# A trunk of attention, mLSTM and two gated feed-forward layers

A Trainium2 kernel in Tile, and a series of changes to it. Each change is traced through the code, then its result is given.

The kernel runs an attention layer, a feed-forward layer, an mLSTM layer and a second feed-forward layer on 256 rows of width 2048, with the residual kept in SBUF as `x`. `Stream` loads each weight chunk into a raw `w` tile, splits it into a high and a low part in an `hl` tile, and TensorE forms products from these parts into the PSUM pools `mmp` (two slots) and `psp` (four slots). In the feed-forward layers, `_ffn_plan` interleaves steps of the generators `up`, `quads` and `down`, each step taking one `hl` tile (only `down_end`, the kernel's last `down`, takes all of its own in one step), while `Weave` issues side work such as `finish` and `sums` between the matmuls. Semaphores derived from each tile's reads and writes order the engines, and a pool slot passes on when the last access of its tile is done.

## The inputs

The reference program's inputs, by name, type and shape:

~~~text
x: float32 [1, 256, 2048]
norm_mix: float32 [2, 2048]
norm_ffn: float32 [2, 2048]
w_in_ab: float32 [1, 2048, 3072]
pool_w: float32 [1, 4, 128, 128]
pool_scale: float32 [1, 512]
q_norm: float32 [1, 128]
k_norm: float32 [1, 128]
w_out_ab: float32 [1, 2048, 2048]
w_in_c: float32 [1, 2048, 8224]
b_gate_c: float32 [1, 32]
h_norm_c: float32 [1, 2048]
w_out_c: float32 [1, 2048, 2048]
w_up: float32 [2, 2048, 11264]
conv_w: float32 [2, 3, 11264]
conv_b: float32 [2, 11264]
w_down: float32 [2, 5632, 2048]
~~~

## The kernel

This version passes the check below. Parts that the changes do not touch are left out, as marked.

~~~python
from contextlib import ExitStack
import numpy as np
import concourse.bass as bass
import concourse.tile as tile
from concourse import mybir
from concourse._compat import with_exitstack
F32 = mybir.dt.float32
F32R = mybir.dt.float32r
AF = mybir.ActivationFunctionType
ALU = mybir.AluOpType
AX = mybir.AxisListType
PSUM = bass.MemoryType.PSUM
P = 128
D = 2048
S = 256
KT = D // P
GRID_W = 64
THETA = 10000.0
EPS = 1e-6
HD = 128
HEADS = 12
KVH = 4
GROUP = HEADS // KVH
WINDOWS = (2, 4, 8, 16)
MH = 8
MD = 256
DFF = 5632
FT = DFF // P
FCH = [4, 8, 8, 8, 8, 8]
CH = 8
NEG = -1.0e30
NGATE = 96 + 8
WARM = 5
ATT_PARTS = [[4 + h for h in range(8)], [0, 1, 2, 3], [4 + h for h in range(8, 12)]]
ML_PARTS = [list(range(12)), list(range(12, 16))]
NG = 4 * KT
NB = D // 512
C_ID = 0
C_ONE = C_ID + P
C_CONV = C_ONE + P
C_PSC = C_CONV + 2 * 88 * 4
C_HN = C_PSC + 4
NC_ALL = C_HN + 16
A_QN = 0
A_COS = A_QN + 512
A_PW = A_COS + 512
A_INV = A_PW + 512
NC_ATT = A_INV + 1024
M_MSK = 0
M_BG = M_MSK + 512
NC_ML = M_BG + 1
class Stream:
    def __init__(self, nc, wpool, spool, srcs, load_ahead, split_ahead):
        self.nc, self.wpool, self.spool, self.srcs = nc, wpool, spool, srcs
        self.la, self.sa = load_ahead, split_ahead
        self.w, self.hl = {}, {}
        self.n_load = self.n_split = self.at = 0
        self.more = None
    def home(self, i, raw):
        if self.more is None or i >= self.more[2]:
            return self.wpool if raw else self.spool
        return ((self.wpool if i % 7 < 6 else self.more[0]) if raw else
                (self.spool if i % 5 < 4 else self.more[1]))
    def load(self, pieces=1):
        i = self.n_load
        src = self.srcs[i]
        kind, src, plus = src if isinstance(src, tuple) else ("plain", src, None)
        width = src.shape[-1]
        n = width // pieces
        w = self.home(i, True).tile([P, CH * P], F32, tag="w", name=f"w{i}")
        for c in range(0, width, n):
            self.nc.sync.dma_start(w[:, c : c + n], src[:, c : c + n])
        if plus is not None:
            self.nc.gpsimd.dma_start(w[:, :width], plus, accum_op=ALU.add)
        self.w[i] = w, n, width, kind
        self.n_load += 1
    def split(self, then=None):
        i = self.n_split
        w, n, width, kind = self.w.pop(i)
        hl = self.home(i, False).tile([P, 2, CH * P], F32R, tag="hl", name=f"hl{i}")
# ... lines 81 to 85 left out
        for c in range(0, width, n):
            (self.nc.vector.tensor_copy if i + c == 0 else self.nc.scalar.copy)(hl[:, 0, c : c + n], w[:, c : c + n])
            self.nc.vector.tensor_sub(hl[:, 1, c : c + n], w[:, c : c + n], hl[:, 0, c : c + n].bitcast(F32))
            then and then(c // n)
        self.hl[i] = hl
        self.n_split += 1
    def ahead(self, i, split=None):
        n = len(self.srcs)
        while self.n_load < min(n, i + self.la + 1):
            if self.n_load >= self.n_split + self.la - self.sa + 1:
                self.split()
            self.load()
        while self.n_split < min(n, i + (self.sa if split is None else split) + 1):
            self.split()
    def next(self):
        i = self.at
        self.ahead(i)
        self.at += 1
        return self.hl.pop(i)
class Weave:
    def __init__(self):
        self.t, self.q = 0.0, []
        self.free = {"pr": 2, "pt": 2, "qt": 2}
    def add(self, gen, delay=0.0):
        self.q.append([self.t + delay, gen])
    def wait(self, ready):
        while not ready():
            yield None
    def take(self, tag):
        yield from self.wait(lambda: self.free[tag])
        self.free[tag] -= 1
    def _run(self, e):
        try:
            d = next(e[1])
        except StopIteration:
            self.q.remove(e)
            return True
        e[0] = self.t + (d or 0.0)
        return d is not None
    def tick(self, dt):
        self.t += dt
        for e in list(self.q):
            if e[0] <= self.t and self._run(e):
                break
    def until(self, done):
        while not done():
            ran = False
            for e in sorted(self.q, key=lambda e: e[0]):
                self.t = max(self.t, e[0])
                ran = self._run(e)
                if ran:
                    break
            assert ran, "no task can run"
@with_exitstack
def trunk(ctx: ExitStack, tc: tile.TileContext, gx, xT, xn, call, catt, cml, weights, out):
    nc = tc.nc
    v, a, g, pe = nc.vector, nc.scalar, nc.gpsimd, nc.tensor
    def pool(name, bufs, **kw):
        return ctx.enter_context(tc.tile_pool(name=name, bufs=bufs, **kw))
    cp = pool("const", 1)
    xp = pool("xres", 1)
    actp = pool("act", 1)
    wp = pool("wraw", 6)
    sp = pool("wsplit", 4)
    smp = pool("small", 2)
    sm1 = pool("small1", 1)
    dram = pool("nd", 2, space=bass.MemoryType.DRAM)
    mmp = pool("mm", 2, space=PSUM)
    psp = pool("ps", 4, space=PSUM)
    cst = cp.tile([P, NC_ALL], F32, tag="call", name="cst")
    gcol = cp.tile([P, NG], F32, tag="gcol", name="gcol")
    a_x = actp.tile([P, KT, S], F32, tag="B1", name="xT")
    x = xp.tile([P, 2, D], F32, tag="x", name="x")
    st = Stream(nc, wp, sp, weights, 5, 2)
    gx0 = actp.tile([P, NG + 2 * S], F32, tag="B0", name="gx0")
    ctx.enter_context(tc.manual_schedule(engines={mybir.EngineType.PE}))
# ... lines 162 to 165 left out
    nc.scalar.dma_start(a_x[:, 2:4, :], xT[:, 0:2, :])
    st.load(2)
    st.load(2)
    for i in range(2, 8):
        nc.sync.dma_start(a_x[:, 2 * i : 2 * i + 2, :], xT[:, 2 * i - 2 : 2 * i, :])
        st.n_load < 5 and st.load()
    wv = Weave()
    ident = cst[:, C_ID : C_ID + P]
    ones = cst[:, C_ONE : C_ONE + P]
    def gain(n, k):
        c = n * KT + k
        return gcol[:, c : c + 1]
    def mm(out_, lhsT, rhs, start, stop):
        pe.matmul(out_, lhsT, rhs, start=start, stop=stop, skip_group_check=True)
    def rsqrt(ss, n, scale, name):
        t = smp.tile([P, n], F32, tag=f"rv{n}", name=f"rv_{name}")
        v.tensor_scalar(t, ss, scale, EPS, ALU.mult, ALU.add)
        y = smp.tile([P, n], F32, tag=f"ry{n}", name=f"ry_{name}")
        g.tensor_tensor(y, t, mhalf[:, :n], ALU.pow)
        e = smp.tile([P, n], F32, tag=f"re{n}", name=f"re_{name}")
        v.tensor_mul(e, y, y)
        v.tensor_mul(e, e, t)
        v.tensor_scalar(e, e, -0.5, 1.5, ALU.mult, ALU.add)
        v.tensor_mul(e, e, y)
        return e
    mhalf = cp.tile([P, 8], F32, tag="mhalf", name="mhalf")
# ... lines 192 to 194 left out
    wps = psp.tile([P, 512], F32, tag="ps", name="wps")
    wact = smp.tile([P, 8], F32, tag="qss", name="wact")
# ... lines 197 to 199 left out
    class Norm:
        def __init__(self, n):
            self.n = n
            self.xx = actp.tile([P, KT, 2, S], F32R, tag="A", name=f"xx{n}")
            self.ss = smp.tile([P, 2, NB], F32, tag="nss", name=f"nss{n}")
            self.blocks, self.R, self.rcol = 0, None, None
        def at(self, k):
            wv.until(lambda: self.blocks > k // 4)
            return self.xx[:, k]
        def add(self, b):
            self.squares(b)
            wv.add(self.block(b), 3.0)
        def block(self, b):
            for k in (4 * b, 4 * b + 2):
                tr = psp.tile([P, 2, S], F32, tag="ps", name=f"xt{self.n}_{k}")
                for j in range(2):
                    for t in range(2):
                        c = (k + j) * P
                        pe.transpose(tr[:, j, t * P : t * P + P], x[:, t, c : c + P], ident)
                for j in range(2):
                    self.parts(k + j, tr[:, j])
                if k == 4 * b:
                    yield 0.5
            self.blocks += 1
        def parts(self, j, src):
            self.high(j, src, gain(self.n, j))
            self.low(j, src, gain(self.n, j))
        def high(self, j, src, gn):
            a.activation(self.xx[:, j, 0, :], src, AF.Copy, scale=gn)
        def low(self, j, src, gn):
            v.scalar_tensor_tensor(
                self.xx[:, j, 1, :], src, gn,
                self.xx[:, j, 0, :].bitcast(F32), ALU.mult, ALU.subtract)
        def squares(self, b):
            for t in range(2):
                sq = sm1.tile([P, 512], F32, tag="sq", name=f"sq{self.n}_{b}{t}")
                a.activation(sq, x[:, t, b * 512 : b * 512 + 512], AF.Square, accum_out=self.ss[:, t, b : b + 1])
        def finish(self):
            n = self.n
            yield from wv.wait(lambda: self.blocks == NB)
            s2 = smp.tile([P, 2], F32, tag="nsum", name=f"nsum{n}")
            v.tensor_reduce(s2, self.ss, AX.X, ALU.add)
            self.rcol = rsqrt(s2, 2, 1.0 / D, f"n{n}")
            yield 2.5
            if n % 2 == 0:
                rr = dram.tile([2, P], F32, tag="rr", name=f"rr{n}")
                g.dma_start(rr.rearrange("t p -> p t"), self.rcol)
                R = sm1.tile([P, S], F32, tag="R", name=f"R{n}")
                g.dma_start(R.rearrange("p (t q) -> p t q", t=2), rr.unsqueeze(0).to_broadcast([P, 2, P]))
                self.R = R
                return
            dg = sm1.tile([P, 2, P], F32, tag="dg", name=f"dg{n}")
            for t in range(2):
                v.tensor_scalar_mul(dg[:, t, :], ident, self.rcol[:, t : t + 1])
            yield 1.0
            pr = psp.tile([P, 512], F32, tag="ps", name=f"npr{n}")
            mm(pr[:, 0:S], ones, dg.rearrange("p a b -> p (a b)"), True, True)
            R = sm1.tile([P, S], F32, tag="R", name=f"R{n}")
            v.tensor_copy(R, pr[:, 0:S])
            self.R = R
    def stat_group(act, kts, name):
        ps = mmp.tile([P, 2, 2, S], F32, tag="mm", name=name)
        stat_part(ps, act, kts, True, True)
        return ps
    def stat_part(ps, act, kts, first, last):
        n = len(kts)
        hl = None
        for i, k in enumerate(kts):
            if i % 4 == 0:
                hl = st.next()
            src = act(k)
            c = (i % 4) * 2 * P
            for m in range(2):
                mm(ps[:, m].rearrange("p a b -> p (a b)"), hl[:, 0, c + m * P : c + m * P + P],
                   src.rearrange("p a b -> p (a b)"), first and i == 0, False)
            for m in range(2):
                mm(ps[:, m, 1, :], hl[:, 1, c + m * P : c + m * P + P], src[:, 0, :], False,
                   last and i == n - 1)
            wv.tick(0.645)
    def mov_part(ps, act, kts, first, last):
        n = len(kts)
        hl = None
        for i, k in enumerate(kts):
            if i % 2 == 0:
                hl = st.next()
            src, c = act(k), i % 2 * 512
            wh, wl = hl[:, 0, c : c + 512], hl[:, 1, c : c + 512]
# ... lines 287 to 292 left out
    def mov_group(act, name, width=512, before=None, after=None):
        ps = mmp.tile([P, 2, 512 if width > 256 else width], F32, tag="mm", name=name)
# ... lines 295 to 312 left out
    def gather(tp, ps, name):
        tb = tp.tile([P, 2, S], F32, tag="tb", name=f"tb_{name}")
        a.copy(tb, ps[:, :, 1, :])
        v.tensor_add(tb, ps[:, :, 0, :], tb)
        return tb
    def bc(ap, n):
        return ap.unsqueeze(1).to_broadcast([ap.shape[0], n, ap.shape[1]])
    def residual(ps, b, eng=None):
        for t in range(2):
            xs = x[:, t, b * 512 : b * 512 + 512]
            v.tensor_add(xs, xs, ps[:, t])
    def out_proj(cat, norm, name, parts, ready):
        pss = [mmp.tile([P, 2, 512], F32, tag="mm", name=f"op{name}_{i}") for i in range(2)]
# ... lines 326 to 329 left out
        for b in range(NB):
            if b >= 2:
                ps = mmp.tile([P, 2, 512], F32, tag="mm", name=f"op{name}_{b}")
# ... lines 333 to 337 left out
    def attention_layer(norm, nxt):
        with ExitStack() as es:
            def lp(name, bufs):
                return es.enter_context(tc.tile_pool(name=name, bufs=bufs, reuse_waits="tile"))
            kp, tp, t1p = lp("att_c", 1), lp("att_t", 2), lp("att_1", 1)
            catb = []
            def cat(k):
                return catb[k // 8][:, k % 8]
            tab = kp.tile([P, 4, 2, P], F32, tag="tab", name="tab")
            def block(ps, ti, dst, name):
                rot = tp.tile([P, 2, 512], F32, tag="rot", name=f"rot_{name}")
                ss = smp.tile([P, 8], F32, tag="qss", name=f"qss_{name}")
                sq = sm1.tile([P, 512], F32, tag="sq", name=f"hsq_{name}")[:, :P]
# ... lines 351 to 354 left out
                for t in range(2):
                    t2 = t1p.tile([P, 512], F32, tag=f"qt2{t}", name=f"qt2_{name}{t}")
# ... lines 357 to 366 left out
                def scales():
                    s3 = ss.rearrange("p (t h) -> p t h", t=2)
                    rc = norm.rcol.unsqueeze(2).to_broadcast([P, 2, 4])
                    for _ in range(2):
                        v.tensor_mul(s3, s3, rc)
                    rq = rsqrt(ss, 8, 1.0 / HD, f"q{name}")
                    r3 = rq.rearrange("p (t h) -> p t h", t=2)
                    v.tensor_mul(r3, r3, rc)
                    return rq
# ... lines 376 to 386 left out
                for h2 in range(2):
                    if name != "k":
                        yield from wv.take("qt")
                    tr = psp.tile([P, 2, S], F32, tag="ps", name=f"tr_{name}{h2}")
# ... lines 391 to 403 left out
            def head(h, qt, hh, kt, vt, rq):
                yield from wv.take("pr")
                kv = h // GROUP
                sc = psp.tile([P, 2, S], F32, tag="ps", name=f"sc{h}")
# ... lines 408 to 413 left out
                mx = smp.tile([P, 2], F32, tag="mx", name=f"mx{h}")
# ... lines 415 to 417 left out
                pr = tp.tile([P, 2, S], F32, tag="pr", name=f"pr{h}")
                sm = smp.tile([P, 2], F32, tag="sm", name=f"sm{h}")
# ... lines 420 to 430 left out
                tr = psp.tile([P, 2, S], F32, tag="ps", name=f"ptr{h}")
# ... lines 432 to 434 left out
                pt = tp.tile([P, 2, 2, S], F32R, tag="pt", name=f"pt{h}")
# ... lines 436 to 440 left out
                ov = psp.tile([P, 2, S], F32, tag="ps", name=f"ov{h}")
# ... lines 442 to 450 left out
                done.add(h)
            def xx(k):
                return norm.xx[:, k]
            def ahead(k):
                if k + 3 < KT:
                    norm.parts(k + 2, a_x[:, k + 2])
                    norm.parts(k + 3, a_x[:, k + 3])
            def x_in(b):
                nc.sync.dma_start(x[:, :, b * 512 : b * 512 + 512], xn[:, :, b * 512 : b * 512 + 512])
            def squares(k):
                if k < 4:
                    x_in(k // 2 + 2)
                if 2 <= k < 10:
                    norm.squares(k // 2 - 1)
                if k == 8:
                    norm.blocks = NB
                if k == 10:
                    nc.sync.dma_start(cst[:, C_CONV:], call[:, C_CONV:])
            def tables(k):
                if k == 6:
                    nc.sync.dma_start(kc, catt[:, :A_PW])
                    nc.sync.dma_start(cst[:, :C_CONV], call[:, :C_CONV])
                if k >= 12:
                    x_in(k // 2 - 6)
                if k == 14:
                    for i in range(4):
                        gn = kc[:, A_QN + i * P : A_QN + (i + 1) * P]
                        tr = kc[:, A_COS + (i % 2) * 2 * P : A_COS + (i % 2 + 1) * 2 * P]
                        v.tensor_mul(tab[:, i], tr.rearrange("p (t d) -> p t d", t=2), bc(gn, 2))
            done = set()
            kt = kp.tile([P, 2, 4, S], F32R, tag="kt", name="kt")
            vt = kp.tile([P, 2, 2, 512], F32R, tag="vt", name="vt")
            def k_block(ps):
                yield from block(ps, 2, lambda h2: kt[:, :, 2 * h2 : 2 * h2 + 2, :], "k")
            def q_block(ps, qb, gap):
                yield from wv.wait(lambda: qb == 0 or f"q{qb - 1}" in done)
                qt = []
                def dst(i):
                    qt.append(tp.tile([P, 2, 2, S], F32R, tag="qt", name=f"qt{qb}{i}"))
                    return qt[i]
                rq = yield from block(ps, 0, dst, f"q{qb}")
                rs = smp.tile([P, 8], F32, tag="rs", name=f"rs{qb}")
# ... lines 493 to 497 left out
            def pool_group(ps, g2):
                if g2 == 0:
                    pw = tp.tile([P, 4, P], F32, tag="rot", name="pw")
                    a.dma_start(pw.rearrange("p g d -> p (g d)"), catt[:, A_PW : A_PW + 512])
                    inv = tp.tile([P, 4, S], F32, tag="rot", name="inv")
# ... lines 503 to 508 left out
                pad = tp.tile([P, 2, S + 16], F32, tag="q0", name=f"pad{g2}")
                for j in range(2):
# ... lines 511 to 518 left out
                    while n < w:
                        nx = t1p.tile([P, S + 16], F32, tag=(f"w{j}", f"qt2{j}")[n.bit_length() % 2],
# ... lines 521 to 529 left out
                py = psp.tile([P, 2, S], F32, tag="ps", name=f"py{g2}")
# ... lines 531 to 539 left out
            kc = tp.tile([P, A_PW], F32, tag="rot", name="katt")
# ... lines 541 to 543 left out
            def then(j):
                norm.low(*srcs[j])
                if j == 0:
                    norm.high(*srcs[1])
# ... lines 548 to 552 left out
            catb.extend(actp.tile([P, 8, 2, S], F32R, tag=f"B{i}", name=f"cat{i}") for i in range(2))
# ... lines 554 to 559 left out
            vf = tp.tile([P, 2, 512], F32, tag="rot", name="vf")
# ... lines 561 to 564 left out
            def v_done():
                yield 2.5
                done.add("v")
# ... lines 568 to 571 left out
            for g2 in range(2):
                wv.add(pool_group(stat_group(xx, list(range(KT)), f"pool{g2}"), g2))
            need = [set(range(8)), {"pool0", "pool1"}, set(range(8, 12))]
            def ready(i):
                wv.until(lambda: need[i] <= done)
            out_proj(cat, nxt, "0", ATT_PARTS, ready)
    def mlstm_layer(norm, nxt):
        with ExitStack() as es:
            def lp(name, bufs):
                return es.enter_context(tc.tile_pool(name=name, bufs=bufs, reuse_waits="tile"))
            kp, tp, t1p = lp("ml_c", 1), lp("ml_t", 2), lp("ml_1", 1)
            kc = kp.tile([P, NC_ML], F32, tag="kc", name="kml")
            a.dma_start(kc, cml)
            catb = [actp.tile([P, 8, 2, S], F32R, tag=f"B{i}", name=f"mcat{i}") for i in range(2)]
            def cat(k):
                return catb[k // 8][:, k % 8]
            def xx(k):
                return norm.at(k)
            gd = es.enter_context(tc.tile_pool(name="ml_d", bufs=1, space=bass.MemoryType.DRAM)).tile(
                [40, S], F32, tag="gd", name="gd")
            gate = []
            def gates(ps):
                gn = t1p.tile([P, 2, P], F32, tag="arg", name="gn")
                g.memset(gn, 0.0)
                for t in range(2):
                    a.activation(gn[:, t].rearrange("p (c h) -> p c h", c=4)[:, :, :MH],
                                 ps[:, t, MD : MD + 32].rearrange("p (c h) -> p c h", c=4),
                                 AF.Copy, scale=norm.rcol[:, t : t + 1])
                yield 3.0
                tr = psp.tile([P, S], F32, tag="ps", name="gtr")[:NGATE]
                for t in range(2):
                    pe.transpose(tr[:, t * P : t * P + P], gn[:, t, :NGATE], ident)
                pre = kp.tile([NGATE, S], F32, tag="pre", name="pre")
                v.tensor_scalar_add(pre, tr, kc[:NGATE, M_BG : M_BG + 1])
                ra = t1p.tile([40, 4, S], F32, tag="og", name="rows_a")
                rb = t1p.tile([40, 4, S], F32, tag="at", name="rows_b")
                la, le, ll, B, gg, M, E, on = (r[:, j, :] for r in (ra, rb) for j in range(4))
                f = gg
                a.copy(f, pre[64:104, :])
                a.activation(la, f, AF.Abs)
                a.activation(le, la, AF.Exp, scale=-1.0)
                a.activation(le, le, AF.Ln, bias=1.0)
                v.scalar_tensor_tensor(ll, f, 0.0, le, ALU.min, ALU.subtract)
# ... lines 615 to 624 left out
                gr = kp.tile([40, S], F32, tag="gr", name="gr")
# ... lines 626 to 628 left out
                cols = psp.tile([P, 2, 2, 40], F32, tag="ps", name="cols")
# ... lines 630 to 634 left out
                mc = kp.tile([P, 2, 8, 2, 2], F32, tag="mc", name="mc")
# ... lines 636 to 640 left out
            def scaled(ps, name, scale):
                u = gather(tp, ps, name)
                v.scalar_tensor_tensor(u, u, scale, bc(norm.R, 2), ALU.mult, ALU.mult)
                r = tp.tile([P, 2, 2, S], F32R, tag=name[0] + "hl", name=f"hl_{name}")
                a.copy(r[:, 0], u)
                v.tensor_sub(r[:, 1], u, r[:, 0].bitcast(F32))
                return r
# ... lines 648 to 653 left out
            def head(h, q, kk, vt, hh):
                yield from wv.wait(lambda: gate)
                gr, mc = gate
                G = t1p.tile([P, 2, S], F32, tag="G", name=f"G{h}")
# ... lines 658 to 660 left out
                arg = t1p.tile([P, 6 * P], F32, tag="arg", name=f"arg{h}")
# ... lines 662 to 666 left out
                qk = psp.tile([P, 2, S], F32, tag="ps", name=f"qk{h}")
# ... lines 668 to 673 left out
                den = smp.tile([P, 4], F32, tag="den", name=f"den{h}")
# ... lines 675 to 677 left out
                r = smp.tile([P, 4], F32, tag="denr", name=f"denr{h}")
# ... lines 679 to 681 left out
                A = t1p.tile([P, 2, S], F32, tag="Amat", name=f"A{h}")
# ... lines 683 to 688 left out
                tr = psp.tile([P, 2, S], F32, tag="ps", name=f"atr{h}")
# ... lines 690 to 692 left out
                at = t1p.tile([P, 2, 2, S], F32R, tag="at", name=f"at{h}")
                a.copy(at[:, 0], tr)
                v.tensor_sub(at[:, 1], tr, at[:, 0].bitcast(F32))
                yield 3.2
                av = psp.tile([P, 2, MD], F32, tag="ps", name=f"av{h}")
                for t in range(2):
                    for s_ in range(2):
                        a_h, a_l = (at[:, i, s_, t * P : t * P + P] for i in range(2))
                        vh, vl = (vt[:, i, s_, hh * MD : hh * MD + MD] for i in range(2))
                        mm(av[:, t, :], a_h, vh, t == 0 and s_ == 0, False)
                        mm(av[:, t, :], a_h, vl, False, False)
                        mm(av[:, t, :], a_l, vh, False, t == 1 and s_ == 1)
                ss = smp.tile([P, 2], F32, tag="hss", name=f"hss{h}")
                hn = tp.tile([P, 2, MD], F32, tag="hn", name=f"hn{h}")
# ... lines 707 to 712 left out
            def gated(ps, heads):
                og = t1p.tile([P, 2, len(heads) * MD], F32, tag="og", name=f"og{heads[0]}")
# ... lines 715 to 717 left out
                for i, h in enumerate(heads):
# ... lines 719 to 727 left out
                    tr = psp.tile([P, 2, S], F32, tag="ps", name=f"htr{h}")
# ... lines 729 to 740 left out
            for hp in range(MH // 2):
                vf = t1p.tile([P, 2, 512], F32, tag="vf", name=f"mvf{hp}")
                for c, n in ((0, MD + 32), (MD, MD)) if hp == 0 else ((0, 512),):
                    ps = mov_group(xx, f"mv{hp}_{c}", n)
                    if hp + c == 0:
                        wv.until(lambda: norm.rcol is not None)
                        wv.add(gates(ps))
                    n = min(n, 512 if hp else MD)
                    for t in range(2):
                        a.activation(vf[:, t, c : c + n], ps[:, t, :n], AF.Copy, scale=norm.rcol[:, t : t + 1])
                vt = t1p.tile([P, 2, 2, 512], F32R, tag="vt", name=f"mvt{hp}")
                a.copy(vt[:, 0], vf)
                v.tensor_sub(vt[:, 1], vf, vt[:, 0].bitcast(F32))
                if hp == 0:
                    nrcol = kp.tile([P, 2], F32, tag="nrcol", name="nrcol")
                    v.tensor_scalar_mul(nrcol, norm.rcol, -1.0)
                for hh in range(2):
                    h = 2 * hp + hh
                    q = scaled(stat_group(xx, list(range(KT)), f"mq{h}"), f"q{h}", MD ** -0.5)
                    kk = scaled(stat_group(xx, list(range(KT)), f"mk{h}"), f"k{h}", 1.0)
                    wv.add(head(h, q, kk, vt, hh))
                wv.add(gated(mov_group(xx, f"mo{hp}"), [2 * hp, 2 * hp + 1]))
            def ready(i):
                wv.until(lambda: set(range(6 + 2 * i)) <= done)
            out_proj(cat, nxt, "1", ML_PARTS, ready)
    def ffn_layer(layer, norm, nxt):
        with ExitStack() as es:
            def lp(name, bufs):
                return es.enter_context(tc.tile_pool(name=name, bufs=bufs, reuse_waits="tile"))
            tp = lp(f"ff{layer}", 2)
            xsp = cp1 = lp(f"fs{layer}", 1)
            def cw(tl, j):
                c = C_CONV + layer * 88 * 4 + tl * 4 + j
                return cst[:, c : c + 1]
            def xx(k):
                return norm.at(k)
            def tail(u, f, gt, i):
                y = tp.tile([P, 2, S], F32, tag="y", name=f"y{layer}_{f}")
                for j in range(2):
                    tl = f + j * FT
                    a.activation(y[:, j, :], u[:, j, :], AF.Identity, scale=cw(tl, 1), bias=cw(tl, 3))
                    v.scalar_tensor_tensor(y[:, j, 1:S], u[:, j, 0 : S - 1], cw(tl, 0), y[:, j, 1:S],
                                           ALU.mult, ALU.add)
                    v.scalar_tensor_tensor(y[:, j, 0 : S - 1], u[:, j, 1:S], cw(tl, 2), y[:, j, 0 : S - 1],
                                           ALU.mult, ALU.add)
                s_ = y[:, 0, :]
                a.activation(s_, s_, AF.Silu)
                v.tensor_mul(s_, s_, y[:, 1, :])
                a.copy(gt[:, i, 0, :], s_)
                v.tensor_sub(gt[:, i, 1, :], s_, gt[:, i, 0, :].bitcast(F32))
            def up(f, gt, i):
                ps = mmp.tile([P, 2, 2, S], F32, tag="mm", name=f"up{layer}_{f}")
                for q in range(KT // 4):
                    stat_part(ps, xx, list(range(4 * q, 4 * q + 4)), q == 0, q == KT // 4 - 1)
                    if q < KT // 4 - 1:
                        yield
                wv.until(lambda: norm.R is not None)
                u = gather(tp, ps, f"up{layer}_{f}")
                v.tensor_mul(u, u, bc(norm.R, 2))
                tail(u, f, gt, i)
            def sums():
                vv = actp.tile([P, 2, KT // 2, S], F32, tag="B1", name=f"v{layer}")
                for h in range(2):
                    ks = slice(8 * h, 8 * h + 8)
                    v.tensor_add(vv[:, 0], norm.xx[:, ks, 0, :].bitcast(F32), norm.xx[:, ks, 1, :].bitcast(F32))
                    yield 5.0
                    q = vv[:, 0].rearrange("p (a k) (t c) -> p a k t c", k=2, t=2)
                    a11, a21, a12, a22 = (q[:, :, k, t, :] for k in range(2) for t in range(2))
                    raw = vv[:, 1].rearrange("p k s -> p (k s)").rearrange("p (j a c) -> p j a c", j=4, a=4)
                    s1, s2, s3, s4 = (raw[:, j] for j in range(4))
                    v.tensor_sub(s1, a21, a22)
                    v.tensor_add(s3, a11, a21)
                    yield 3.0
                    v.scalar_tensor_tensor(s2, s1, -1.0, a11, ALU.mult, ALU.subtract)
                    v.tensor_sub(s4, s3, a12)
                    v.tensor_sub(s4, s4, a22)
                    yield 4.0
                    for j in range(4):
                        hi, lo = (sx[:, j, 4 * h : 4 * h + 4, i, :] for i in range(2))
                        a.copy(hi, raw[:, j])
                        v.tensor_sub(lo, raw[:, j], hi.bitcast(F32))
                        yield 2.0
            def product(bank, act, w, c, first, last):
                (xh, xl), (wh, wl) = act, (w[:, j, c : c + 512] for j in range(2))
                mm(bank, xh, wh, first, False)
                mm(bank, xh, wl, False, False)
                mm(bank, xl, wh, False, last)
                wv.tick(0.68)
            def block_of(k, t):
                return [norm.xx[:, k, j, t * P : t * P + P] for j in range(2)]
            def sum_of(j, p):
                return [sx[:, j, p, i, :] for i in range(2)]
            def quads(fs, gt, i0, name):
                banks = {}
                m = KT // 2
                for p in range(m):
                    ends = p == 0, p == m - 1
                    for k in range(3):
                        hl = st.next()
                        if p == 0:
                            if k == 0:
                                two = mmp.tile([P, 2, 512], F32, tag="mm", name=f"p13_{name}")
                                banks[1], banks[3] = two[:, 0], two[:, 1]
                            else:
                                for j in ((5, 7), (6, 4))[k - 1]:
                                    banks[j] = psp.tile([P, 512], F32, tag="ps", name=f"p{j}_{name}")
# ... lines 847 to 850 left out
                        if p == m - 1 and k == 0:
                            c12 = cp1.tile([P, 512], F32, tag="c12", name=f"c12_{name}")
                            a.copy(c12, banks[1])
                        if p == m - 1 and k == 2:
                            c12, c21, c22 = decode(banks, c12, name)
                            wv.add(finish(c12, c22, fs[2:], gt, i0 + 2, name), 7.0)
                        yield
                for p in range(0, m, 2):
                    hl = st.next()
                    for n in range(2):
                        product(banks[1], block_of(2 * (p + n) + 1, 0), hl, n * 512, False, p + n == m - 1)
                    if p == m - 2:
                        c11 = cp1.tile([P, 512], F32, tag="c11", name=f"c11_{name}")
                        a.activation(c11, banks[1], AF.Copy, scale=norm.rcol[:, 0:1])
                        wv.add(finish(c11, c21, fs[:2], gt, i0, name), 4.0)
                    yield
            def decode(banks, c12, name):
                r1 = norm.rcol[:, 1:2]
                c21 = cp1.tile([P, 512], F32, tag="c21", name=f"c21_{name}")
                c22 = cp1.tile([P, 512], F32, tag="c22", name=f"c22_{name}")
                v.tensor_add(c12, c12, banks[6])
                v.tensor_add(c21, c12, banks[7])
                a.activation(c21, c21, AF.Copy, scale=r1)
                a.activation(c12, c12, AF.Copy, scale=n0)
                v.scalar_tensor_tensor(c12, banks[3], n0, c12, ALU.mult, ALU.add)
                v.scalar_tensor_tensor(c12, banks[5], n0, c12, ALU.mult, ALU.add)
                v.scalar_tensor_tensor(c22, banks[5], r1, c21, ALU.mult, ALU.add)
                v.scalar_tensor_tensor(c21, banks[4], r1, c21, ALU.mult, ALU.subtract)
                return c12, c21, c22
            def finish(top, bottom, fs, gt, i0, name):
                for n, f in enumerate(fs):
                    tr = psp.tile([P, 2, S], F32, tag="ps", name=f"tr{layer}_{f}")
                    for j in range(2):
                        for t, src in enumerate((top, bottom)):
                            c = (2 * j + n) * P
                            pe.transpose(tr[:, j, t * P : t * P + P], src[:, c : c + P], ident)
                    u = tp.tile([P, 2, S], F32, tag="tb", name=f"tb_{layer}_{f}")
                    a.copy(u, tr)
                    tail(u, f, gt, i0 + n)
                    yield 2.5
            def down_end(gt, b, kts):
                parts = [(0, 0, 512), (1, 0, 512)]
                pss = [psp.tile([P, 512], F32, tag="ps", name=f"end{i}") for i in range(2)]
                n = len(kts)
                def terms(i, k, hl):
                    t, c0, c1 = parts[i]
                    ps = pss[i][:, : c1 - c0]
                    wh, wl = (hl[:, j, k % 2 * 512 + c0 : k % 2 * 512 + c1] for j in range(2))
                    xh, xl = (gt[:, k, j, t * P : t * P + P] for j in range(2))
                    mm(ps, xh, wh, k == kts[0], False)
                    mm(ps, xh, wl, False, False)
                    mm(ps, xl, wh, False, k == kts[-1])
                for k in kts[:-2]:
                    if k % 2 == 0:
                        hl = st.next()
                    for i in range(2):
                        terms(i, k, hl)
                hl = st.next()
                for i, (t, c0, c1) in enumerate(parts):
                    for k in kts[-2:]:
# ... lines 911 to 914 left out
            def down(c, gt, b):
                kts = list(range(FCH[c]))
                last = c == len(FCH) - 1
                if last and nxt is None and b == NB - 1:
                    down_end(gt, b, kts)
                    return
                ps = mmp.tile([P, 2, 512], F32, tag="mm", name=f"dn{layer}_{c}_{b}")
                for k in range(0, len(kts), 2):
                    mov_part(ps, lambda k: gt[:, k], kts[k : k + 2], k == 0, k == len(kts) - 2)
                    if k < len(kts) - 2:
                        yield
                residual(ps, b)
                if last and nxt is None:
                    nc.sync.dma_start(out[:, :, b * 512 : b * 512 + 512], x[:, :, b * 512 : b * 512 + 512])
                elif last:
                    nxt.add(b)
                yield
            wv.add(norm.finish(), 4.0)
            sx = xsp.tile([P, 4, KT // 2, 2, P], F32R, tag="sx", name=f"sx{layer}")
            n0 = xsp.tile([P, 1], F32, tag="n0", name=f"n0_{layer}")
            def sums_ready():
                yield from wv.wait(lambda: norm.R is not None)
                v.tensor_scalar_mul(n0, norm.rcol[:, 0:1], -1.0)
                yield from sums()
            wv.add(sums_ready(), 8.0)
            st.la, st.sa, st.more = 7, 3, (lp(f"fw{layer}", 1), lp(f"fh{layer}", 1), st.at + len(_ffn_plan()))
            gts, run = {}, {}
            for step in _ffn_plan():
                kind, c = step[:2]
                if kind != "d" and c not in gts:
                    gts[c] = actp.tile([P, 8, 2, S], F32R, tag=f"B{c % 2}", name=f"g{layer}_{c}")
                key = step[:3]
                if key not in run:
                    f0 = sum(FCH[:c])
                    run[key] = (up(f0 + step[2], gts[c], step[2]) if kind == "n" else
                                down(c, gts[c], step[2]) if kind == "d" else
                                quads([f0 + 4 + j for j in range(4)], gts[c], 4, f"{layer}_{c}"))
                next(run[key], None)
            for e in run.values():
                assert next(e, None) is None
            st.la, st.sa, st.more = 5, 2, None
    norms = [Norm(0), None]
    norms[1] = Norm(1)
    attention_layer(norms[0], norms[1])
    norms.append(Norm(2))
    ffn_layer(0, norms[1], norms[2])
    norms.append(Norm(3))
    mlstm_layer(norms[2], norms[3])
    ffn_layer(1, norms[3], None)
def _stat(w, kts):
    k = len(kts)
    t = w.reshape(k, P, 2, P)[:, :, :, :]
    return t.reshape(k // 4, 4, P, 2, P).transpose(0, 2, 1, 3, 4).reshape(k // 4, P, CH * P)
def _mov(w):
    return w.reshape(-1, 2, P, 512).transpose(0, 2, 1, 3).reshape(-1, P, CH * P)
def _out_chunks(w, parts):
    t = w.reshape(KT, P, D)
    def some(kts, c):
        return _mov(t[kts][:, :, c : c + 512].reshape(len(kts) * P, 512))
    out = [some(kts, c) for kts in parts for c in (0, 512)]
    return np.concatenate(out + [some(sum(parts, []), c) for c in range(1024, D, 512)])
def _att_chunks(w_in, w_out):
    pool_w, q_w = 512, HEADS * HD
    cols = [pool_w + q_w, pool_w, pool_w + q_w + 512, pool_w + 512, pool_w + 1024]
    a = [_mov(w_in[:, c : c + 512]) for c in cols]
    a += [_stat(w_in[:, c : c + 256], range(KT)) for c in (0, 256)]
    return np.concatenate(a), _out_chunks(w_out, ATT_PARTS)
def _ml_chunks(w_in, w_out):
    a = []
    for hp in range(MH // 2):
        c = 2 * D + hp * 512
        a.append(_mov(w_in[:, c : c + 512]) if hp else _stat(w_in[:, c + MD : c + 512], range(KT)))
        for h in (2 * hp, 2 * hp + 1):
            for part in (0, 1):
                c = part * D + h * MD
                a.append(_stat(w_in[:, c : c + 256], range(KT)))
        wo = w_in[:, 3 * D + hp * 512 : 3 * D + hp * 512 + 512]
        a.append(_mov(wo))
    return np.concatenate(a), _out_chunks(w_out, ML_PARTS)
def _up_chunks(w):
    t = w.reshape(KT // 4, 4, P, 2, FT, P)
    return np.ascontiguousarray(t.transpose(4, 0, 2, 1, 3, 5)).reshape(FT * (KT // 4), P, CH * P)
def _down_chunks(w):
    out, k0 = [], 0
    for n in FCH:
        rows = w[k0 * P : (k0 + n) * P]
        out += [_mov(rows[:, c : c + 512]) for c in range(0, D, 512)]
        k0 += n
    return np.concatenate(out)
def _ffn_plan():
    plan = []
    for c, n in enumerate(FCH):
        whole = n - 4 if c else n
        fill = [("n", c, i) for i in range(whole)]
        if c:
            down = [("d", c - 1, b) for b in range(NB)]
            fill = fill[:2] + down[:1] + fill[2:3] + down[1:2] + fill[3:] + down[2:]
        slots = []
        for e in fill:
            slots += [e] * (4 if e[0] == "n" else FCH[e[1]] // 2)
        if not c:
            plan += slots
            continue
        m, late = KT // 2, c == len(FCH) - 1
        here = [[] for _ in slots]
        if c > 1:
            for k in range(4):
                here[k + 1].append(("s", c - 1, 0))
        first, end = (0, len(slots)) if c == 1 else (8, len(slots)) if not late else (6, 24)
        for k in range(3 * m):
            here[first + k * (end - first) // (3 * m)].append(("s", c, 0))
        if late:
            for k in range(4):
                here[end + k].append(("s", c, 0))
        for e, extra in zip(slots, here):
            plan += [e] + extra
    for b in range(NB):
        plan += [("d", len(FCH) - 1, b)] * (FCH[-1] // 2)
    return plan
def _quad_chunks(w):
    out = []
    for c in range(1, len(FCH)):
        f = sum(FCH[:c]) + FCH[c] - 4
        t = w.reshape(KT // 2, 2, P, 2, FT, P)[:, :, :, :, f : f + 4]
        t = t.reshape(KT // 2, 2, P, 2, 2, 2, P).transpose(0, 1, 4, 2, 3, 5, 6).reshape(KT // 2, 2, 2, P, 512)
        b11, b12, b21, b22 = (t[:, k, n] for k in range(2) for n in range(2))
        def two(l, r):
            return np.concatenate([l, r], axis=2)
        out.append(np.stack([two(b11, b22), two(b12, b12), two(b22, b21)], axis=1))
        out.append(two(b21[0::2], b21[1::2])[:, None])
    n = len(FCH) - 1
    return (np.ascontiguousarray(np.concatenate(out[0::2]).reshape(n, KT // 2, 3, P, CH * P)),
            np.ascontiguousarray(np.concatenate(out[1::2]).reshape(n, KT // 4, P, CH * P)))
def _ffn_order(up, dn, qm, qe):
    pos, seq = {}, []
    d0 = [sum(FCH[:c]) // 2 * NB for c in range(len(FCH))]
    for step in _ffn_plan():
        kind, c, i = step
        n = pos.get(step, 0)
# ... lines 1054 to 1058 left out
        elif n < 3 * (KT // 2):
            p, k = n // 3, n % 3
            w = [qm[c - 1, p, j] for j in range(3)]
            seq.append((w[0], ("one", w[1], w[0]), ("two", w[2], None))[k])
        else:
            seq.append(qe[c - 1, n - 3 * (KT // 2)])
    return seq
def _constants():
    rows = S // GRID_W
    row = np.repeat(np.arange(rows), GRID_W).astype(np.float32)
    col = np.tile(np.arange(GRID_W), rows).astype(np.float32)
# ... lines 1070 to 1074 left out
    sign = np.tile(np.repeat(np.array([-1.0, 1.0], np.float32), 32), 2)
# ... lines 1076 to 1087 left out
def kernel(**inputs):
# ... lines 1089 to 1093 left out
    def per_part(vec):
        return vec.reshape(-1, P).T
# ... lines 1096 to 1105 left out
    def rolled(vec):
        return vec.reshape(2, 2, 32)[:, ::-1].reshape(HD)
    def rep(vec):
        return np.broadcast_to(vec.reshape(1, -1), (P, vec.size))
# ... lines 1110 to 1135 left out
    t = {k: nc.dram_tensor(f"in_{k}", val.shape, F32, kind="ExternalInput").ap() for k, val in arrays.items()}
    o = nc.dram_tensor("out", (P, 2, D), F32, kind="ExternalOutput").ap()
    def chunks(name):
        return [t[name][j] for j in range(arrays[name].shape[0])]
    def ffn(l):
        return _ffn_order(chunks(f"up{l}"), chunks(f"dn{l}"), t[f"qm{l}"], t[f"qe{l}"])
# ... lines 1142 to 1150 left out
~~~

## The check

Each version is built for the chip and then run in the instruction-level simulator with its race detector on. The run must end, and the outputs must be finite and agree with the reference within bounds. A version can fail by a data race (a PSUM bank conflict among them), a semaphore race, a deadlock, NaN or inf, wrong values, a read of memory that it has not written, or a refusal by the build. The simulator fills memory that was never written with NaN and refuses most reads of bytes that still belong to an earlier tile. Tile gives a tile its slot at its first write; tiles of one tag take their slots in the order in which the code first writes them, while other ready work may be reordered; a deadlock over slots is found when the kernel is built.

## Change 1, to the kernel above

~~~diff
--- before.py
+++ after.py
@@ -865,9 +865,11 @@
                         wv.add(finish(c11, c21, fs[:2], gt, i0, name), 4.0)
                     yield
             def decode(banks, c12, name):
-                r1 = norm.rcol[:, 1:2]
-                c21 = cp1.tile([P, 512], F32, tag="c21", name=f"c21_{name}")
-                c22 = cp1.tile([P, 512], F32, tag="c22", name=f"c22_{name}")
+                r0, r1 = norm.rcol[:, 0:1], norm.rcol[:, 1:2]
+                c21 = tp.tile([P, 512], F32, tag="c21", name=f"c21_{name}")
+                c22 = tp.tile([P, 512], F32, tag="c22", name=f"c22_{name}")
+                n0 = smp.tile([P, 1], F32, tag="n0", name=f"n0_{name}")
+                a.mul(n0, r0, -1.0)
                 v.tensor_add(c12, c12, banks[6])
                 v.tensor_add(c21, c12, banks[7])
                 a.activation(c21, c21, AF.Copy, scale=r1)
@@ -931,13 +933,11 @@
                 yield
             wv.add(norm.finish(), 4.0)
             sx = xsp.tile([P, 4, KT // 2, 2, P], F32R, tag="sx", name=f"sx{layer}")
-            n0 = xsp.tile([P, 1], F32, tag="n0", name=f"n0_{layer}")
             def sums_ready():
                 yield from wv.wait(lambda: norm.R is not None)
-                v.tensor_scalar_mul(n0, norm.rcol[:, 0:1], -1.0)
                 yield from sums()
             wv.add(sums_ready(), 8.0)
-            st.la, st.sa, st.more = 7, 3, (lp(f"fw{layer}", 1), lp(f"fh{layer}", 1), st.at + len(_ffn_plan()))
+            st.la, st.sa = 7, 3
             gts, run = {}, {}
             for step in _ffn_plan():
                 kind, c = step[:2]
@@ -952,7 +952,7 @@
                 next(run[key], None)
             for e in run.values():
                 assert next(e, None) is None
-            st.la, st.sa, st.more = 5, 2, None
+            st.la, st.sa = 5, 2
     norms = [Norm(0), None]
     norms[1] = Norm(1)
     attention_layer(norms[0], norms[1])
~~~

The change drops `st.more` while keeping `st.la` 7 and `st.sa` 3, moves `c21` and `c22` to `tp`, and computes `n0` inside `decode`. Two things are to be checked: whether six `wp` and four `sp` slots hold every `w` and `hl` tile live at once, and whether the local `n0` equals `-norm.rcol[:, 0:1]` before each of its reads.

With `self.more is None`, `home` always returns `self.wpool` or `self.spool`. Before load i, `ahead` tests `self.n_load >= self.n_split + self.la - self.sa + 1`, a distance of 7 - 3 + 1 = 5, and splits one tile if it is met. At most i-4 to i are then unsplit, five tiles; with the `w` of a `"one"` chunk, which stays live until the split of its `"two"` chunk, at most six are live, for six slots. `next` for chunk i splits through i+3, whose `hl` takes the slot of i-1. The code issues each chunk's matmuls before it takes the next chunk, so those of i-1 come first. The dropped pools held 4 and 8 KiB per partition; the second slots of `c21` and `c22` take 2 KiB each.

The assignment in `decode` makes `n0` local. `a.mul(n0, r0, -1.0)` precedes its three reads, the `scale=n0` activation and the products with `banks[3]` and `banks[5]`, and tracked dependencies order them. `norm.rcol` exists: chunk 0's `up` steps wait for `norm.R`, which `Norm.finish` sets after `rcol`. Both places hold.

Verdict: it passes the check.

Result: the version passed the check.

## Change 2, to the kernel above

~~~diff
--- before.py
+++ after.py
@@ -792,8 +792,7 @@
                 ps = mmp.tile([P, 2, 2, S], F32, tag="mm", name=f"up{layer}_{f}")
                 for q in range(KT // 4):
                     stat_part(ps, xx, list(range(4 * q, 4 * q + 4)), q == 0, q == KT // 4 - 1)
-                    if q < KT // 4 - 1:
-                        yield
+                    yield
                 wv.until(lambda: norm.R is not None)
                 u = gather(tp, ps, f"up{layer}_{f}")
                 v.tensor_mul(u, u, bc(norm.R, 2))
~~~

The change makes `up` yield after every `stat_part` call, the last one included. Two things are to be checked: whether `_ffn_plan` resumes each `up` often enough for `gather` and `tail` to write `gt` before `down` reads it, and whether each `up`'s `ps` in `mmp` is read and released before a later `mm` tile needs its slot.

`KT // 4` is 4, so `up` calls `stat_part` four times, and `_ffn_plan` lists each `("n", c, i)` four times. With four yields, the fourth `next(run[key], None)` stops before `gather`. `gather` and `tail` are issued only by `for e in run.values():`, after the whole plan. `down` of chunk 0 lies inside the plan, so it reads `gt` before any write. That fault would show in a run; slots are settled earlier, at the build.

`mmp` has two slots of tag `mm`. The first two `up` tiles of chunk 0 take both, and the third needs one. The first is released only once its `gather` has read `ps`. That `gather` writes a `tb` tile of `tp`, and chunk 1's `finish` writes tiles of that tag earlier in the code. `finish` transposes `c12`, a copy of `banks[1]`, which lies in the `mm` tile of `quads`, first written after the third `up` tile. So the third `up` waits for `gather`, `gather` for `finish`, `finish` for `quads`, and `quads` for the third `up`. The circle closes and the build deadlocks.

Verdict: it deadlocks.

Result: the version deadlocked.

~~~text
DeadlockException: Deadlock detected!
Tile hl94_2709 (needed by I-2710, InstTensorCopy from kernel.py::87) is waiting for a slot of tag 'hl' of pool 'fh0' (bufs=1); all of that tag's slots are held by hl89_2594.
Tile w104_2845 (needed by I-2846, InstDMACopy from kernel.py::72) is waiting for a slot of tag 'w' of pool 'fw0' (bufs=1); all of that tag's slots are held by w97_2684.
Tile up0_2_2637 (needed by I-2643, InstMatmult from kernel.py::179) is waiting for a slot of tag 'mm' of pool 'mm' (bufs=2); all of that tag's slots are held by up0_0_2416, up0_1_2547.
Tile hl93_2686 (needed by I-2687, InstTensorCopy from kernel.py::87) is waiting for a slot of tag 'hl' of pool 'wsplit' (bufs=4); all of that tag's slots are held by hl88_2571, hl90_2618, hl91_2640, hl92_2663.
[cut]
~~~

## Change 3, to the kernel above

~~~diff
--- before.py
+++ after.py
@@ -865,9 +865,11 @@
                         wv.add(finish(c11, c21, fs[:2], gt, i0, name), 4.0)
                     yield
             def decode(banks, c12, name):
-                r1 = norm.rcol[:, 1:2]
+                r0, r1 = norm.rcol[:, 0:1], norm.rcol[:, 1:2]
                 c21 = cp1.tile([P, 512], F32, tag="c21", name=f"c21_{name}")
                 c22 = cp1.tile([P, 512], F32, tag="c22", name=f"c22_{name}")
+                n0 = smp.tile([P, 1], F32, tag="n0", name=f"n0_{name}")
+                a.mul(n0, r0, -1.0)
                 v.tensor_add(c12, c12, banks[6])
                 v.tensor_add(c21, c12, banks[7])
                 a.activation(c21, c21, AF.Copy, scale=r1)
~~~

The change makes `decode` compute its own `n0` in a `smp` tile with `a.mul`, shadowing the `xsp` tile that `sums_ready` still writes. Two things are to be checked: whether the local `n0` holds `-norm.rcol[:, 0:1]` at every read in `decode`, and whether the new `n0` tag fits in `smp` and its two slots are released across successive `decode` calls.

The assignment `n0 = smp.tile(...)` makes `n0` a local name throughout `decode`. `a.mul(n0, r0, -1.0)` writes it from `norm.rcol[:, 0:1]`. Three later lines read it: the activation with `scale=n0` and the two `v.scalar_tensor_tensor` calls on `banks[3]` and `banks[5]`. The Trainium skill's VectorE page reports that a ScalarE accumulator output used as the next instruction's `scale` is read stale when no semaphore lies between, so one engine's program order is not enough; here the tracked write and reads supply the semaphore. `norm.rcol` is set, because chunk 0's `up` steps wait for `norm.R`, which `Norm.finish` assigns later than `rcol`. Every read sees the negated column.

The tag holds one float per partition in each of two slots. `decode` runs once for each of chunks 1 to 5, in each of two layers. A third `n0` takes the first one's slot, whose last reader is the `banks[5]` product of that earlier `decode`. That product needs its own chunk's matmuls and what earlier chunks release, such as the `c12` slot, but nothing from a later `decode`, so the slot returns. The `xsp` tile is still written once per layer, and no printed line reads it.

Verdict: it passes the check.

Result: the version passed the check.
